# A change to a kernel

A Trainium2 kernel in Tile for eight cores. Each change is traced through the code before it is run; then its result is given, and at the end why.

## The inputs

From the reference program:

~~~python
D_MODEL = 2048
BATCH = 1
SEQ = 1024
DEPTH = 1
MIX_WIDTH = D_MODEL
DA_HEADS = 8
DA_HEAD_DIM = 64
DA_WIDTH = DA_HEADS * 2 * DA_HEAD_DIM
GDN_HEADS = 8
GDN_HEAD_DIM = 128
GDN_WIDTH = GDN_HEADS * GDN_HEAD_DIM
CONV_K = 4
GDN_CHUNK = 64
Q_BLOCK = 128
REL_BUCKETS = 32
REL_MAX_DIST = 128
RMS_EPS = 1e-6
NEG_INF = -1e30
IN_COLS = 4 * DA_WIDTH + 4 * GDN_WIDTH + 2 * GDN_HEADS
kernel_name = "hymba_diffattn_gdn_hybrid"
_drawn_inputs = setup_float32
def setup_float32(seed: int = 0) -> dict:
    key = jax.random.key(0)
    ks = jax.random.split(key, 16)
    f32 = jnp.float32
    x = jax.random.normal(ks[0], (BATCH, SEQ, D_MODEL), f32)
    norm_w = 1.0 + 0.02 * jax.random.normal(ks[1], (DEPTH, D_MODEL), f32)
    w_in = jax.random.normal(ks[2], (DEPTH, D_MODEL, IN_COLS), f32) * (D_MODEL ** -0.5)
    w_out = jax.random.normal(ks[3], (DEPTH, MIX_WIDTH, D_MODEL), f32) * (MIX_WIDTH ** -0.5)
    lambda_q1 = 0.1 * jax.random.normal(ks[4], (DEPTH, DA_HEAD_DIM), f32)
    lambda_k1 = 0.1 * jax.random.normal(ks[5], (DEPTH, DA_HEAD_DIM), f32)
    lambda_q2 = 0.1 * jax.random.normal(ks[6], (DEPTH, DA_HEAD_DIM), f32)
    lambda_k2 = 0.1 * jax.random.normal(ks[7], (DEPTH, DA_HEAD_DIM), f32)
    da_subln_w = 1.0 + 0.02 * jax.random.normal(ks[8], (DEPTH, 2 * DA_HEAD_DIM), f32)
    rel_bias = 0.5 * jax.random.normal(ks[9], (REL_BUCKETS, DA_HEADS), f32)
    conv_w = jax.random.normal(ks[10], (DEPTH, CONV_K, 3 * GDN_WIDTH), f32) * (CONV_K ** -0.5)
    a_log = jnp.log(jax.random.uniform(ks[11], (DEPTH, GDN_HEADS), f32, 1.0, 16.0))
    dt_bias = 0.1 * jax.random.normal(ks[12], (DEPTH, GDN_HEADS), f32)
    gdn_norm_w = 1.0 + 0.02 * jax.random.normal(ks[13], (DEPTH, GDN_HEAD_DIM), f32)
    final_norm_w = 1.0 + 0.02 * jax.random.normal(ks[14], (D_MODEL,), f32)
    return {"x": x, "norm_w": norm_w, "w_in": w_in, "w_out": w_out,
            "lambda_q1": lambda_q1, "lambda_k1": lambda_k1, "lambda_q2": lambda_q2, "lambda_k2": lambda_k2,
            "da_subln_w": da_subln_w, "rel_bias": rel_bias, "conv_w": conv_w, "a_log": a_log,
            "dt_bias": dt_bias, "gdn_norm_w": gdn_norm_w, "final_norm_w": final_norm_w}
def setup_float32(seed=0):
    import zlib
    import numpy as np
    out = dict(_drawn_inputs(seed))
    spreads = {}
    factors = {'norm_w': 3.085,
     'lambda_k1': 5.876,
     'lambda_q2': 6.25,
     'da_subln_w': 8.0,
     'dt_bias': 8.0,
     'gdn_norm_w': 8.0,
     'final_norm_w': 2.785}
    for name, (base, spread) in spreads.items():
        noise = np.random.default_rng([zlib.crc32(name.encode()), seed]).standard_normal(out[name].shape)
        drawn = base * np.exp(spread * noise) if base else spread * noise
        out[name] = __import__('jax').numpy.asarray(drawn.astype(out[name].dtype))
    for name, factor in factors.items():
        out[name] = (out[name] * factor).astype(out[name].dtype)
    return out
def setup_inputs():
    return {k: jnp.asarray(v).astype(jnp.bfloat16) for k, v in setup_float32(0).items()}
~~~

## The kernel

This version passes the check below.

~~~python
import math
import numpy as np
import ml_dtypes
import concourse.bass as bass
import concourse.tile as tile
from concourse import mybir
BF = mybir.dt.bfloat16
F32 = mybir.dt.float32
ALU = mybir.AluOpType
ACT = mybir.ActivationFunctionType
AX = mybir.AxisListType
T = 1024
D = 2048
KT = 16
NB = 8
EPS = 1e-6
LAMBDA_INIT = 0.8 - 0.6 * math.exp(-0.3 * 0)
CORES = ("core_a", "core_b", "hbm")
GROUPS = [list(range(8))]
NXP = 4
PIECES = [(0, 1), (2, 3), (4, 5), (6,), (7,)]
MASKED = -1e30
def input_shard_spec():
    return {
        "w_out": (None, None, CORES),
        "rel_bias": (None, CORES),
        "a_log": (None, CORES),
        "dt_bias": (None, CORES),
        "final_norm_w": (CORES,),
    }
def _bucket(n):
    n = np.maximum(n, 0)
    large = 16 + (np.log(np.maximum(n, 16).astype(np.float32) / np.float32(16)) / np.float32(math.log(128 / 16)) * np.float32(16)).astype(np.int32)
    large = np.minimum(large, 31)
    return np.where(n < 16, n, large)
def _consts():
    p = np.arange(128)
    ident = np.eye(128, dtype=np.float32)
    upper = (p[:, None] <= p[None, :]).astype(np.float32)
    masks = [((p[:, None] // 16 == p[None, :] // 16) & (p[:, None] > p[None, :]))]
    for b in (16, 32, 64):
        masks.append((p[:, None] // (2 * b) == p[None, :] // (2 * b)) & (p[:, None] // b > p[None, :] // b))
    causal = np.where(p[:, None] >= p[None, :], 0.0, MASKED)
    place = np.zeros((128, 2, 192), np.float32)
    place[p, p // 64, 64 + p % 64] = 1.0
    place = place.reshape(128, 384)
    f = np.concatenate([ident, np.ones((128, 128)), upper, causal], axis=1).astype(np.float32)
    b = np.concatenate([ident, np.ones((128, 128)), place, ident[::-1]] + [m for m in masks] + [m.T for m in masks], axis=1).astype(ml_dtypes.bfloat16)
    m = np.arange(1152)
    dist = 1023 - m
    oh = np.zeros((33, 1152), np.float32)
    bk = _bucket(dist)
    ok = dist >= 0
    oh[bk[ok], m[ok]] = 1.0
    oh[32, m[~ok]] = 1.0
    return f, b, oh.astype(ml_dtypes.bfloat16)
def kernel(tc, ins, outs):
    nc = tc.nc
    x = ins["x"][0, :, :]
    w_in = ins["w_in"][0, :, :]
    w_out = ins["w_out"][0, :, :]
    out = outs[0][0, :, :]
    cf_np, cb_np, oh_np = _consts()
    cf_d = nc.inline_tensor(cf_np, name="cf_const")
    cb_d = nc.inline_tensor(cb_np, name="cb_const")
    oh_d = nc.inline_tensor(oh_np, name="oh_const")
    rb_d = nc.dram_tensor("rb_scratch", [1, 1152], BF)
    pid = nc.partition_id()
    import contextlib
    es = contextlib.ExitStack()
    with es:
        const = es.enter_context(tc.sbuf_pool(name="const", bufs=1))
        big = es.enter_context(tc.sbuf_pool(name="big", bufs=1))
        wk = es.enter_context(tc.sbuf_pool(name="wk", bufs=2))
        psum = es.enter_context(tc.psum_pool(name="psum", bufs=2))
        ees = contextlib.ExitStack()
        early = ees.enter_context(tc.sbuf_pool(name="early", bufs=1))
        wv = w_in[:, 0:8192].rearrange("(k p) (s c) -> p k s c", p=128, s=8)
        wg = early.tile([128, KT, 3, 128], BF, name="wg")
        wqk = big.tile([128, KT, 2, 128], BF, name="wqk", tag="wqk")
        wx = big.tile([128, KT, 3, 128], BF, name="wx")
        wab = early.tile([128, KT, 16], BF, name="wab")
        xg0 = [big.tile([128, 8, 4, 64], BF, name=f"xg0{j}", tag=f"xg0{j}") for j in range(NXP)]
        xg1 = [big.tile([128, 8, 8, 64], BF, name=f"xg1{j}") for j in range(2)]
        xo = early.tile([128, D], BF, name="xo")
        xTo = early.tile([128, 2, KT, 64], BF, name="xTo")
        def xsl(kt, h, r0, r1):
            if h:
                return xg1[kt // 8][:, r0:r1, kt % 8, :]
            return xg0[kt // 4][:, r0:r1, kt % 4, :]
        def xrhs(kt, h):
            return xsl(kt, h, 0, 8)
        def wsec(dst, s0, s1, d0, k0, k1):
            for s in range(s0, s1):
                nc.sync.dma_start(out=dst[:, k0:k1, d0 + s - s0, :], in_=wv[:, k0:k1, s, bass.ds(pid * 128, 128)])
        cb = const.tile([128, 11 * 128 + 384], BF, name="cb")
        ident = cb[:, 0:128]
        onesb = cb[:, 128:256]
        place = cb[:, 256:640].rearrange("p (h c) -> p h c", h=2)
        flip = cb[:, 640:768]
        masks = [cb[:, 768 + i * 128:896 + i * 128] for i in range(4)]
        masksT = [cb[:, 1280 + i * 128:1408 + i * 128] for i in range(4)]
        cf = const.tile([128, 512], F32, name="cf")
        identf, onesf, upperf, causal = (cf[:, i * 128:(i + 1) * 128] for i in range(4))
        vrow = const.tile([32, 128], BF, name="vrow")
        nc.vector.memset(vrow[:], 0.0)
        for h in range(2):
            nc.sync.dma_start(out=xo[h * 64:(h + 1) * 64, :], in_=x[bass.ds(pid * 64 + h * 512, 64), :])
        nc.scalar.dma_start(out=cb[:, 0:128], in_=cb_d[:, 0:128])
        nc.scalar.dma_start(out=vrow[0:16, :], in_=ins["norm_w"][0, :].rearrange("(k p) -> k p", p=128))
        wsec(wg, 4, 7, 0, 0, 4)
        nc.scalar.dma_start(out=wab[:], in_=w_in[:, 8192:8208].rearrange("(k p) c -> p k c", p=128))
        nc.scalar.dma_start(out=vrow[16:28, :], in_=ins["conv_w"][0, :, :].rearrange("j (s c) -> (j s) c", c=1024)[:, bass.ds(pid * 128, 128)])
        nc.scalar.dma_start(out=vrow[28:29, :], in_=ins["da_subln_w"][:, :])
        nc.scalar.dma_start(out=vrow[29:30, :], in_=ins["gdn_norm_w"][:, :])
        ad = const.tile([128, 2], BF, name="ad")
        nc.scalar.dma_start(out=ad[:, 0:1], in_=ins["a_log"][:, :].to_broadcast([128, 1]))
        nc.scalar.dma_start(out=ad[:, 1:2], in_=ins["dt_bias"][:, :].to_broadcast([128, 1]))
        neghalf = const.tile([128, 16], F32, name="neghalf")
        nc.gpsimd.memset(neghalf[:], -0.5)
        sqo = big.tile([128, KT, 2, 128], BF, name="sqo", tag="wqk")
        rown = const.tile([128, 4], F32, name="rown")
        nc.scalar.activation(sqo[:, 0:8, :, :].rearrange("p a b c -> p (a b c)"), xo[:], ACT.Square, accum_out=rown[:, 0:1])
        nc.gpsimd.tensor_scalar(rown[:, 1:2], rown[:, 0:1], 1.0 / D, EPS, ALU.mult, ALU.add)
        nc.gpsimd.tensor_tensor(rown[:, 2:3], rown[:, 1:2], neghalf[:, 0:1], ALU.pow)
        wsec(wg, 4, 7, 0, 4, 8)
        nc.sync.dma_start(out=cb[:, 128:640], in_=cb_d[:, 128:640])
        nc.sync.dma_start(out=cf[:, 0:256], in_=cf_d[:, 0:256])
        wsec(wg, 4, 7, 0, 8, 12)
        wsec(wg, 4, 7, 0, 12, 16)
        nc.sync.dma_start(out=cf[:, 256:], in_=cf_d[:, 256:])
        nc.sync.dma_start(out=cb[:, 640:], in_=cb_d[:, 640:])
        lamv = const.tile([128, 4, 64], BF, name="lamv")
        for i, n in enumerate(("lambda_q1", "lambda_k1", "lambda_q2", "lambda_k2")):
            nc.sync.dma_start(out=lamv[:, i, :], in_=ins[n][0:1, :].to_broadcast([128, 64]))
        fw = const.tile([128, 256], BF, name="fw")
        nc.sync.dma_start(out=fw[:], in_=ins["final_norm_w"][:].unsqueeze(0).to_broadcast([128, 256]))
        rbt = const.tile([33, 1], BF, name="rbt")
        nc.vector.memset(rbt[:], MASKED)
        nc.sync.dma_start(out=rbt[0:32, :], in_=ins["rel_bias"][:, :])
        oht = early.tile([33, 1152], BF, name="oht")
        nc.sync.dma_start(out=oht[:], in_=oh_d[:, :])
        pe_order = tc.manual_schedule(engines={mybir.EngineType.PE})
        pe_order.__enter__()
        vt = const.tile([128, 32], F32, name="vt")
        vt_ps = psum.tile([128, 16], BF, name="vt_ps", tag="sc")
        nc.tensor.transpose(vt_ps[:], vrow[0:16, :], ident[0:16, 0:16])
        nc.vector.tensor_copy(vt[:, 0:16], vt_ps[:])
        arecv = const.tile([128, 8, 6], BF, name="arecv")
        asend = const.tile([128, 8, 6], BF, name="asend")
        def own(k0):
            tp = psum.tile([128, 4, 128], BF, name="tpo", tag="sc")
            for k in range(4):
                nc.tensor.transpose(tp[:, k, :], xo[:, (k0 + k) * 128:(k0 + k + 1) * 128], ident)
            nc.vector.tensor_tensor(xTo[:, :, k0:k0 + 4, :], tp[:].rearrange("p k (h t) -> p h k t", h=2), vt[:, k0:k0 + 4].unsqueeze(1).unsqueeze(3).to_broadcast([128, 2, 4, 64]), ALU.mult)
        acc = [[None] * 3, [None] * 3]
        def p1(h, s, kt):
            if kt == 0:
                acc[h][s] = psum.tile([128, 512], F32, name="acc", tag="gd1" if (h, s) in ((0, 2), (1, 1)) else "pj")
            nc.tensor.matmul(acc[h][s][:].rearrange("p (a b) -> p a b", b=64), lhsT=wg[:, kt, s, :], rhs=xrhs(kt, h), start=kt == 0, stop=kt == KT - 1)
        with tc.collective(replica_groups=GROUPS, shared_outs=[t[:] for t in xg0 + xg1] + [arecv[:]], sems=NXP + 3) as cc:
            for j in range(NXP):
                own(4 * j)
                inc = cc.remote_dma_broadcast_einops(xg0[j][:], xTo[:, 0, 4 * j:4 * j + 4, :], remote_sem=cc.sems[j], repeat="R p k t -> S p R k t")
                cc.wait_inc(cc.sems[j], inc, acquire=[xg0[j][:]])
            vt_ps2 = psum.tile([128, 32], BF, name="vt_ps2", tag="sc")
            nc.tensor.transpose(vt_ps2[:], vrow[:], ident[0:32, 0:32])
            nc.vector.tensor_copy(vt[:, 16:32], vt_ps2[:, 16:32])
            nc.vector.tensor_scalar(vt[:, 28:29], vt[:, 28:29], 1.0 - LAMBDA_INIT, None, ALU.mult)
            abo_ps = psum.tile([128, 16], F32, name="abo_ps", tag="gd0")
            for kt in range(KT):
                for h in range(2):
                    nc.tensor.matmul(abo_ps[h * 64:h * 64 + 64, :], lhsT=xTo[:, h, kt, :], rhs=wab[:, kt, :], start=kt == 0, stop=kt == KT - 1)
            abo = const.tile([128, 8, 3], F32, name="abo")
            nc.vector.tensor_scalar(abo[:, :, 0:2], abo_ps[:].rearrange("p (j h) -> p h j", j=2), rown[:, 2:3], None, ALU.mult)
            nc.vector.tensor_copy(abo[:, :, 2:3], rown[:, 2:3].unsqueeze(1).to_broadcast([128, 8, 1]))
            nc.vector.tensor_copy(asend[:, :, 0:3], abo[:])
            nc.vector.tensor_tensor(asend[:, :, 3:6], abo[:], asend[:, :, 0:3], ALU.subtract)
            dgw = [[None] * 4 for _ in range(3)]
            for s in (1, 0, 2):
                for j in range(4):
                    d = early.tile([128, 128], BF, name=f"dgw{s}{j}")
                    nc.vector.tensor_scalar(d[:], ident, vt[:, 16 + 3 * j + s:17 + 3 * j + s], None, ALU.mult)
                    dgw[s][j] = d
            inc = cc.remote_dma_broadcast_einops(arecv[:], asend[:], remote_sem=cc.sems[NXP], rearrange="R p S f -> S p R f")
            cc.wait_inc(cc.sems[NXP], inc, acquire=[arecv[:]])
            for j in range(2):
                inc = cc.remote_dma_broadcast_einops(xg1[j][:], xTo[:, 1, 8 * j:8 * j + 8, :], remote_sem=cc.sems[NXP + 1 + j], repeat="R p k t -> S p R k t")
                cc.wait_inc(cc.sems[NXP + 1 + j], inc, acquire=[xg1[j][:]])
        for w, n in ((wqk, 2), (wx, 3)):
            for i in range(n):
                nc.vector.tensor_copy(w[:, 0, i, 0:1], arecv[:, 0, 0:1])
        wsec(wqk, 0, 2, 0, 0, KT)
        wsec(wx, 2, 4, 0, 0, KT)
        wsec(wx, 7, 8, 2, 0, KT)
        for kt in range(KT - 2):
            for s in range(3):
                p1(0, s, kt)
        rstd_bc = big.tile([128, T], F32, name="rstd_bc")
        def rstd_row(h):
            rb_ps = psum.tile([128, 512], F32, name="rb_ps", tag="gd0")
            for l in range(2):
                dg = early.tile([128, 8, 64], BF, name="dg", bufs=2)
                nc.vector.tensor_tensor(dg[:], place[:, h, 64:128].unsqueeze(1).to_broadcast([128, 8, 64]), arecv[:, :, 2 + 3 * l:3 + 3 * l].to_broadcast([128, 8, 64]), ALU.mult)
                nc.tensor.matmul(rb_ps[:].rearrange("p (r i) -> p r i", r=8), lhsT=onesb, rhs=dg[:], start=l == 0, stop=l == 1)
            nc.scalar.copy(rstd_bc[:, h * 512:(h + 1) * 512], rb_ps[:])
        rstd_row(0)
        sel = psum.tile([128, 2, 4, 6], F32, name="sel", tag="sc")
        for h in range(2):
            nc.tensor.matmul(sel[:, h, :, :], lhsT=place[:, h, 64:192], rhs=arecv[:, 0::2, :], start=True, stop=False)
            nc.tensor.matmul(sel[:, h, :, :], lhsT=place[:, h, 0:128], rhs=arecv[:, 1::2, :], start=False, stop=True)
        abr = const.tile([128, NB, 6], F32, name="abr")
        nc.vector.tensor_copy(abr[:], sel[:].rearrange("p h b f -> p (h b) f"))
        nc.vector.tensor_tensor(abr[:, :, 0:3], abr[:, :, 0:3], abr[:, :, 3:6], ALU.add)
        ab = abr[:, :, 0:2]
        rstd = const.tile([128, NB], F32, name="rstd")
        nc.vector.tensor_copy(rstd[:], abr[:, :, 2])
        pre = [early.tile([128, T + 3], BF, name=f"pre{s}") for s in range(3)]
        for s in range(3):
            nc.gpsimd.memset(pre[s][:, 0:3], 0.0)
        G = [{}, {}]
        def conv(g, fill):
            d = G[g]
            tag = f"gd{g}"
            for s in (1, 0, 2):
                nc.vector.tensor_tensor(pre[s][:, 3 + g * 512:3 + (g + 1) * 512], acc[g][s][:], rstd_bc[:, g * 512:(g + 1) * 512], ALU.mult)
            us = d["us"] = {}
            for s in (1, 0, 2):
                ps = psum.tile([128, 512], F32, name="cv", tag=tag)
                for j in range(4):
                    nc.tensor.matmul(ps[:], lhsT=dgw[s][j][:], rhs=pre[s][:, j + g * 512:j + (g + 1) * 512], start=j == 0, stop=j == 3)
                fill()
                th = early.tile([128, 512], F32, name="cth", bufs=2)
                nc.scalar.activation(th[:], ps[:], ACT.Tanh, scale=0.5)
                u = early.tile([128, 4, 128], BF, name=f"u{s}", bufs=1 if s == 2 else 2)
                nc.vector.scalar_tensor_tensor(u[:].rearrange("p a b -> p (a b)"), th[:], 1.0, ps[:], ALU.add, ALU.mult)
                us[s] = u
        for kt in range(KT - 2, KT):
            for s in range(3):
                p1(0, s, kt)
        for kt in range(8):
            p1(1, 1, kt)
        rest = list(range(8, KT))
        def fill():
            for _ in range(2):
                p1(1, 1, rest.pop(0))
        conv(0, fill)
        while rest:
            fill()
        rstd_row(1)
        pe_order.__exit__(None, None, None)
        ea = const.tile([128, 1], F32, name="ea")
        dtb = const.tile([128, 1], F32, name="dtb")
        nc.vector.tensor_copy(dtb[:], ad[:, 1:2])
        beta = const.tile([128, NB], F32, name="beta")
        sp = const.tile([128, 4, NB], F32, name="sp")
        gdec = const.tile([128, NB], F32, name="gdec")
        nc.scalar.activation(ea[:], ad[:, 0:1], ACT.Exp)
        nc.scalar.activation(beta[:], ab[:, :, 0], ACT.Exp, scale=-1.0)
        nc.vector.tensor_scalar(beta[:], beta[:], 1.0, None, ALU.add)
        nc.vector.reciprocal(beta[:], beta[:])
        nc.vector.tensor_scalar(sp[:, 0, :], ab[:, :, 1], dtb[:], None, ALU.add)
        nc.vector.tensor_scalar(sp[:, 1, :], sp[:, 0, :], 0.0, None, ALU.max)
        nc.scalar.activation(sp[:, 2, :], sp[:, 0, :], ACT.Abs)
        nc.scalar.activation(sp[:, 2, :], sp[:, 2, :], ACT.Exp, scale=-1.0)
        nc.scalar.activation(sp[:, 3, :], sp[:, 2, :], ACT.Ln, bias=1.0)
        nc.vector.tensor_tensor(gdec[:], sp[:, 1, :], sp[:, 3, :], ALU.add)
        nc.vector.tensor_scalar(gdec[:], gdec[:], ea[:], -1.0, ALU.mult, ALU.mult)
        nbeta = const.tile([128, NB], F32, name="nbeta")
        nc.vector.tensor_scalar(nbeta[:], beta[:], -1.0, None, ALU.mult)
        hbeta = const.tile([128, NB], F32, name="hbeta")
        nc.vector.tensor_scalar(hbeta[:], beta[:], 0.5, None, ALU.mult)
        gc_ps = psum.tile([128, NB], F32, name="gc_ps", tag="sc")
        nc.tensor.matmul(gc_ps[:], lhsT=upperf, rhs=gdec[:], start=True, stop=True)
        gcol = const.tile([128, NB], F32, name="gcol")
        nc.vector.tensor_copy(gcol[:], gc_ps[:])
        def bc4(col, n=4):
            return col.unsqueeze(2).to_broadcast([128, n, 128])
        glast = const.tile([128, NB], F32, name="glast")
        Dm, Dn, eG = [], [], []
        for h in range(2):
            hs = slice(h * 4, h * 4 + 4)
            gr_ps = psum.tile([128, 4, 128], F32, name="gr_ps", tag="sc")
            gu = early.tile([128, 4, 128], F32, name="gu", bufs=1)
            nc.vector.tensor_tensor(gu[:], upperf.unsqueeze(1).to_broadcast([128, 4, 128]), bc4(gdec[:, hs]), ALU.mult)
            nc.tensor.matmul(gr_ps[:], lhsT=onesf, rhs=gu[:], start=True, stop=True)
            nc.vector.tensor_copy(glast[:, hs], gr_ps[:, :, 127])
            md = early.tile([128, 4, 128], F32, name="md", bufs=2)
            nc.vector.tensor_tensor(md[:], causal.unsqueeze(1).to_broadcast([128, 4, 128]), gr_ps[:], ALU.subtract)
            Dh = big.tile([128, 4, 128], BF, name=f"Dm{h}")
            Nh = big.tile([128, 4, 128], BF, name=f"Dn{h}")
            eh = big.tile([128, 4, 128], BF, name=f"eG{h}")
            nc.scalar.activation(eh[:], gr_ps[:], ACT.Exp)
            for c in range(4):
                nc.scalar.activation(Dh[:, c, :], md[:, c, :], ACT.Exp, bias=gcol[:, h * 4 + c:h * 4 + c + 1])
            nc.gpsimd.tensor_tensor(Nh[:], Dh[:], bc4(nbeta[:, hs]), ALU.mult)
            Dm.append(Dh)
            Dn.append(Nh)
            eG.append(eh)
        expg = const.tile([128, NB], F32, name="expg")
        egl = const.tile([128, NB], F32, name="egl")
        kdf = const.tile([128, NB], F32, name="kdf")
        bge = const.tile([128, NB], F32, name="bge")
        nc.scalar.activation(expg[:], gcol[:], ACT.Exp)
        nc.scalar.activation(egl[:], glast[:], ACT.Exp)
        nc.vector.tensor_tensor(kdf[:], glast[:], gcol[:], ALU.subtract)
        nc.scalar.activation(kdf[:], kdf[:], ACT.Exp)
        nc.vector.tensor_tensor(bge[:], beta[:], expg[:], ALU.mult)
        def prep(g):
            d = G[g]
            tag = f"gd{g}"
            gs = slice(g * 4, g * 4 + 4)
            us = d["us"]
            st_ps = psum.tile([128, 2, 4], F32, name="st_ps", tag=tag)
            for i, s in enumerate((1, 0)):
                sq = early.tile([128, 4, 128], BF, name="sq")
                nc.scalar.activation(sq[:], us[s][:], ACT.Square)
                for c in range(4):
                    nc.tensor.matmul(st_ps[:, i, c:c + 1], lhsT=sq[:, c, :], rhs=onesb[:, 0:1], start=True, stop=True)
            rqk = const.tile([128, 2, 4], F32, name=f"rqk{g}")
            nc.vector.tensor_scalar(rqk[:, 0, :], st_ps[:, 0, :], 4.0 * EPS, None, ALU.add)
            nc.vector.tensor_scalar(rqk[:, 1, :], st_ps[:, 1, :], 128.0, 512.0 * EPS, ALU.mult, ALU.add)
            for i in range(2):
                nc.gpsimd.tensor_tensor(rqk[:, i, :], rqk[:, i, :], neghalf[:, 0:4], ALU.pow)
            tok = {}
            for nm, s, sc in (("k", 1, rqk[:, 0, :]), ("q", 0, rqk[:, 1, :]), ("v", 2, hbeta[:, gs])):
                tp = psum.tile([128, 4, 128], BF, name="tpk", tag=tag)
                for c in range(4):
                    nc.tensor.transpose(tp[:, c, :], us[s][:, c, :], ident)
                o = big.tile([128, 4, 128], BF, name=f"tok_{nm}{g}")
                nc.vector.tensor_tensor(o[:], tp[:], bc4(sc), ALU.mult)
                tok[nm] = o
                if nm != "v":
                    tp = psum.tile([128, 4, 128], BF, name="tph", tag=tag)
                    for c in range(4):
                        nc.tensor.transpose(tp[:, c, :], o[:, c, :], ident)
                    o2 = big.tile([128, 4, 128], BF, name=f"hT_{nm}{g}")
                    nc.scalar.copy(o2[:], tp[:])
                    tok[nm + "T"] = o2
            d["khT"], d["qhT"], d["vb"] = tok["kT"], tok["qT"], tok["v"]
            d["kbg"] = big.tile([128, 4, 128], BF, name=f"kbg{g}")
            nc.gpsimd.tensor_tensor(d["kbg"][:], tok["k"][:], bc4(bge[:, gs]), ALU.mult)
            d["kdec"] = tok["k"]
            nc.gpsimd.tensor_tensor(tok["k"][:], tok["k"][:], bc4(kdf[:, gs]), ALU.mult)
            d["qgT"] = eG[g]
            nc.gpsimd.tensor_tensor(eG[g][:], tok["qT"][:], eG[g][:], ALU.mult)
        def invert(g):
            d = G[g]
            tag = f"gd{g}"
            khT, qhT, kbg = d["khT"], d["qhT"], d["kbg"]
            YT = d["YT"] = big.tile([128, 4, 128], BF, name=f"YT{g}", tag=f"tok_q{g}")
            nwT = d["nwT"] = big.tile([128, 4, 128], BF, name=f"nwT{g}", tag=f"hT_k{g}")
            qkT = d["qkT"] = big.tile([128, 4, 128], BF, name=f"qkT{g}")
            pool = early if g == 0 else wk
            def gp(dt=F32):
                return psum.tile([128, 4, 128], dt, name="gp", tag=tag)
            def st(nm):
                if nm in ("N1T", "N2T", "N3T"):
                    return pool.tile([128, 4, 128], BF, name=nm, bufs=1)
                return pool.tile([128, 4, 128], BF, name="st", bufs=8)
            def mm4(lhs, rhs, dt=F32):
                ps = gp(dt)
                for c in range(4):
                    nc.tensor.matmul(ps[:, c, :], lhsT=lhs[:, c, :], rhs=rhs[:, c, :], start=True, stop=True)
                return ps
            def tr4(a):
                ps = gp(BF)
                for c in range(4):
                    nc.tensor.transpose(ps[:, c, :], a[:, c, :], ident)
                return ps
            def ev(nm, ps, eng):
                o = st(nm)
                if eng == "a":
                    nc.scalar.copy(o[:], ps[:])
                else:
                    nc.vector.tensor_copy(o[:], ps[:])
                return o
            def evadd(nm, ps, a):
                o = st(nm)
                nc.vector.tensor_tensor(o[:], ps[:], a[:], ALU.add)
                return o
            def mask(nm, a, m, eng):
                o = st(nm)
                eng.tensor_tensor(o[:], a[:], m.unsqueeze(1).to_broadcast([128, 4, 128]), ALU.mult)
                return o
            kk = mm4(khT, khT)
            N = st("N")
            nc.vector.tensor_tensor(N[:], kk[:], Dn[g][:], ALU.mult)
            nt_ps = tr4(N)
            NT = ev("NT", nt_ps, "a")
            N0T = mask("N0T", NT, masksT[0], nc.vector)
            N0 = mask("N0", N, masks[0], nc.vector)
            NlT = [None] + [mask(f"N{l}T", NT, masksT[l], nc.gpsimd) for l in (1, 2, 3)]
            idb = ident.unsqueeze(1).to_broadcast([128, 4, 128])
            Y = st("Y0")
            nc.vector.tensor_tensor(Y[:], N0T[:], idb, ALU.add)
            P, PT = N0, N0T
            for lv in range(3):
                P2 = ev("P", mm4(PT, P), "a")
                if lv < 2:
                    P2T = ev("PT", mm4(P, PT), "v")
                    PT = P2T
                P = P2
                Y = evadd("Y", mm4(P, Y), Y)
            X = ev("X", tr4(Y), "a")
            for l in (1, 2, 3):
                C = ev("C", mm4(NlT[l], X), "a")
                if l < 3:
                    Xn = evadd("Xn", mm4(Y, C), X)
                    Y = evadd("Y", mm4(C, Y), Y)
                    X = Xn
                else:
                    ps = mm4(C, Y)
                    nc.vector.tensor_tensor(YT[:], ps[:], Y[:], ALU.add)
            nc.scalar.mul(nwT[:], mm4(kbg, YT)[:], -1.0)
            qk = mm4(qhT, khT)
            qkm = st("qkm")
            nc.vector.tensor_tensor(qkm[:], qk[:], Dm[g][:], ALU.mult)
            nc.scalar.copy(qkT[:], tr4(qkm)[:])
        state = {}
        oraw = [wk.tile([128, 4, 128], F32, name=f"oraw{h}", bufs=1) for h in range(2)]
        def chain(b):
            d, c = G[b // 4], b % 4
            tag = "gd0"
            S, Sb = state.get("S"), state.get("Sb")
            vn_ps = psum.tile([128, 128], F32, name="vn_ps", tag=tag)
            nc.tensor.matmul(vn_ps[:], lhsT=d["YT"][:, c, :], rhs=d["vb"][:, c, :], start=True, stop=b == 0)
            if b:
                nc.tensor.matmul(vn_ps[:], lhsT=d["nwT"][:, c, :], rhs=Sb[:], start=False, stop=True)
            vn = wk.tile([128, 128], BF, name="vn")
            nc.vector.tensor_copy(vn[:], vn_ps[:])
            if b < NB - 1:
                kv = psum.tile([128, 128], F32, name="kv", tag=tag)
                nc.tensor.matmul(kv[:], lhsT=d["kdec"][:, c, :], rhs=vn[:], start=True, stop=True)
                Sbn = wk.tile([128, 128], BF, name="Sb")
                Sn = wk.tile([128, 128], F32, name="S")
                if b:
                    nc.vector.scalar_tensor_tensor(Sbn[:], S[:], egl[:, b:b + 1], kv[:], ALU.mult, ALU.add)
                    nc.vector.scalar_tensor_tensor(Sn[:], S[:], egl[:, b:b + 1], kv[:], ALU.mult, ALU.add)
                else:
                    nc.vector.tensor_copy(Sbn[:], kv[:])
                    nc.vector.tensor_copy(Sn[:], kv[:])
                state["S"], state["Sb"] = Sn, Sbn
            og_ps = psum.tile([128, 128], F32, name="og_ps", tag=tag)
            if b:
                nc.tensor.matmul(og_ps[:], lhsT=d["qgT"][:, c, :], rhs=Sb[:], start=True, stop=False)
            nc.tensor.matmul(og_ps[:], lhsT=d["qkT"][:, c, :], rhs=vn[:], start=b == 0, stop=True)
            nc.scalar.copy(oraw[b // 4][:, c, :], og_ps[:])
        prep(0)
        invert(0)
        for s in (0, 2):
            for kt in range(KT):
                p1(1, s, kt)
        conv(1, lambda: None)
        prep(1)
        for b in range(4):
            chain(b)
        invert(1)
        lam = const.tile([128, 4], F32, name="lam")
        nc.vector.tensor_copy(lam[:, 0:2], gcol[:, 0:2])
        lj = early.tile([128, 64], F32, name="lj")
        for i in range(2):
            nc.vector.tensor_tensor_reduce(lj[:], lamv[:, 2 * i, :], lamv[:, 2 * i + 1, :], 1.0, 0.0, ALU.mult, ALU.add, lam[:, i:i + 1])
        nc.scalar.activation(lam[:, 0:2], lam[:, 0:2], ACT.Exp)
        nc.vector.tensor_tensor(lam[:, 2:3], lam[:, 1:2], lam[:, 0:1], ALU.subtract)
        nc.vector.tensor_scalar(lam[:, 2:3], lam[:, 2:3], -LAMBDA_INIT, None, ALU.add)
        rbrow = early.tile([1, 1152], BF, name="rbrow")
        for c in range(3):
            rps = psum.tile([1, 384], F32, name="rps", tag="sc")
            nc.tensor.matmul(rps[:], lhsT=rbt[:], rhs=oht[:, c * 384:(c + 1) * 384], start=True, stop=True)
            nc.scalar.copy(rbrow[:, c * 384:(c + 1) * 384], rps[:])
        nc.sync.dma_start(out=rb_d[:, :], in_=rbrow[:])
        biast = big.tile([128, T], BF, name="biast")
        src = rb_d[:, :]
        biasr = early.tile([128, T], BF, name="biasr")
        nc.sync.dma_start(out=biasr[:], in_=bass.AP(src.tensor, 0, [[1, 128], [1, T]]))
        for h in range(2):
            fps = psum.tile([128, 512], F32, name="fps", tag="sc")
            nc.tensor.matmul(fps[:], lhsT=flip, rhs=biasr[:, h * 512:(h + 1) * 512], start=True, stop=True)
            nc.scalar.copy(biast[:, h * 512:(h + 1) * 512], fps[:])
        qT = big.tile([128, T], BF, name="qT")
        kTt = big.tile([128, T], BF, name="kTt")
        def run(gen):
            for _ in gen:
                pass
        def project_qk(h):
            for s, dst in ((0, qT), (1, kTt)):
                ps = psum.tile([128, 512], F32, name="pqk", tag="pj")
                for kt in range(KT):
                    nc.tensor.matmul(ps[:].rearrange("p (a b) -> p a b", b=64), lhsT=wqk[:, kt, s, :], rhs=xrhs(kt, h), start=kt == 0, stop=kt == KT - 1)
                    if kt < KT - 1:
                        yield 0.26
                if s == 0:
                    nc.vector.scalar_tensor_tensor(dst[:, h * 512:(h + 1) * 512], ps[:], 0.125, rstd_bc[:, h * 512:(h + 1) * 512], ALU.mult, ALU.mult)
                else:
                    nc.vector.tensor_tensor(dst[:, h * 512:(h + 1) * 512], ps[:], rstd_bc[:, h * 512:(h + 1) * 512], ALU.mult)
                yield 0.26
        for b in range(4, NB):
            chain(b)
        vda, gz = [None] * 2, [[None] * 2, [None] * 2]
        pending, deferred = [], []
        def v_tokens(h, vT):
            tp = psum.tile([128, 4, 128], BF, name="vtp", tag="pj")
            for c in range(4):
                nc.tensor.transpose(tp[:, c, :], vT[:, c * 128:(c + 1) * 128], ident)
            vda[h] = big.tile([128, 4, 128], BF, name=f"vda{h}")
            nc.vector.tensor_tensor(vda[h][:], tp[:], bc4(rstd[:, h * 4:h * 4 + 4]), ALU.mult)
        def project(h, sections=(0, 1, 2)):
            hs = slice(h * 512, h * 512 + 512)
            vT = None
            for s in sections:
                ps = psum.tile([128, 512], F32, name="pvz", tag="pj")
                for kt in range(KT):
                    nc.tensor.matmul(ps[:].rearrange("p (a b) -> p a b", b=64), lhsT=wx[:, kt, s, :], rhs=xrhs(kt, h), start=kt == 0, stop=kt == KT - 1)
                    if kt < KT - 1:
                        yield 0.26
                    if vT is not None and kt == 3:
                        v_tokens(h, vT)
                        vT = None
                        yield 0.27
                if s == 0:
                    vT = wk.tile([128, 512], BF, name="vT", bufs=1)
                    nc.scalar.copy(vT[:], ps[:])
                    if s == sections[-1]:
                        pending.append((h, vT))
                else:
                    xh = wk.tile([128, 512], F32, name="xh", bufs=1)
                    nc.vector.scalar_tensor_tensor(xh[:], ps[:], 0.5, rstd_bc[:, hs], ALU.mult, ALU.mult)
                    th = wk.tile([128, 512], F32, name="th", bufs=1)
                    nc.scalar.activation(th[:], xh[:], ACT.Tanh)
                    gz[s - 1][h] = big.tile([128, 512], BF, name=f"gz{s}{h}")
                    g = gz[s - 1][h]
                    if h == 0:
                        nc.vector.scalar_tensor_tensor(g[:], th[:], 1.0, xh[:], ALU.add, ALU.mult)
                    else:
                        deferred.append(lambda g=g, th=th, xh=xh: nc.vector.scalar_tensor_tensor(g[:], th[:], 1.0, xh[:], ALU.add, ALU.mult))
                yield 0.26
        gdn_ogs = [None] * 2
        def gdn_norm(h):
            s1 = wk.tile([128, 8], F32, name="gdn_s")
            jk = wk.tile([128, 128], BF, name="jk")
            for c in range(4):
                nc.scalar.activation(jk[:], oraw[h][:, c, :], ACT.Square, accum_out=s1[:, c:c + 1])
            nc.gpsimd.tensor_scalar(s1[:, 0:4], s1[:, 0:4], 1.0 / 128, EPS, ALU.mult, ALU.add)
            nc.gpsimd.tensor_tensor(s1[:, 4:8], s1[:, 0:4], neghalf[:, 0:4], ALU.pow)
            ogs = wk.tile([128, 4, 128], BF, name=f"gdn_ogs{h}", bufs=1)
            for c in range(4):
                nc.scalar.activation(ogs[:, c, :], oraw[h][:, c, :], ACT.Copy, scale=s1[:, 4 + c:5 + c])
            gdn_ogs[h] = ogs
        def gdn_out(h):
            ogs = gdn_ogs[h]
            tp = psum.tile([128, 4, 128], BF, name="gtp", tag="gd0")
            for c in range(4):
                nc.tensor.transpose(tp[:, c, :], ogs[:, c, :], ident)
            mine = late.tile([128, 512], BF, name="mineg", bufs=1)
            nc.vector.scalar_tensor_tensor(mine[:], tp[:].rearrange("p c t -> p (c t)"), vt[:, 29:30], gz[1][h][:], ALU.mult, ALU.mult)
            return mine
        st = [{} for _ in range(NB)]
        def a_scores(b, m):
            n = (b + 1) * 128
            d = st[b].setdefault(m, {})
            sb = d["sb"] = wk.tile([128, T], F32, name="sb")
            mx = d["mx"] = wk.tile([128, 4], F32, name="mx", bufs=4)
            pieces = [(c0, min(c0 + 512, n)) for c0 in range(0, n, 512)]
            d["last"] = len(pieces) - 1
            for pi, (c0, c1) in enumerate(pieces):
                sps = psum.tile([128, 512], F32, name="sps", tag="gd0" if m else "sc")
                nc.tensor.matmul(sps[:, 0:c1 - c0], lhsT=qT[m * 64:(m + 1) * 64, b * 128:(b + 1) * 128], rhs=kTt[m * 64:(m + 1) * 64, c0:c1], start=True, stop=True)
                off = T - n
                nc.vector.tensor_tensor_reduce(sb[:, c0:c1], sps[:, 0:c1 - c0], biast[:, off + c0:off + c1], -1.0, 3e38 if pi == 0 else mx[:, 0:1], ALU.add, ALU.min, mx[:, pi:pi + 1])
        def a_exp(b, m):
            n = (b + 1) * 128
            d = st[b][m]
            mx, last = d["mx"], d["last"]
            pt = d["pt"] = late.tile([128, T], BF, name=f"pt{m}")
            nc.scalar.activation(pt[:, 0:n], d["sb"][:, 0:n], ACT.Exp, scale=-1.0, bias=mx[:, last:last + 1], accum_out=mx[:, 2:3])
        def a_dg(b, m):
            d = st[b][m]
            mx = d["mx"]
            nc.vector.reciprocal(mx[:, 3:4], mx[:, 2:3])
            dgb = d["dg"] = wk.tile([128, 128], BF, name=f"dgb{m}")
            if m == 0:
                nc.vector.tensor_scalar(dgb[:], ident, mx[:, 3:4], None, ALU.mult)
            else:
                nc.vector.tensor_scalar(dgb[:], ident, mx[:, 3:4], lam[:, 2:3], ALU.mult, ALU.mult)
        def a_ap(b):
            at = st[b]["at"] = late.tile([128, T], BF, name="at", bufs=1)
            for c0 in range(0, b + 1, 4):
                c1 = min(c0 + 4, b + 1)
                aps = psum.tile([128, 512], F32, name="aps", tag="gd1")
                for c in range(c0, c1):
                    for m in range(2):
                        nc.tensor.matmul(aps[:, (c - c0) * 128:(c - c0 + 1) * 128], lhsT=st[b][m]["pt"][:, c * 128:(c + 1) * 128], rhs=st[b][m]["dg"][:], start=m == 0, stop=m == 1)
                nc.scalar.copy(at[:, c0 * 128:c1 * 128], aps[:, 0:(c1 - c0) * 128])
        def a_av(b):
            at = st[b]["at"]
            o_ps = psum.tile([128, 128], F32, name="o_ps", tag="gd1")
            for c in range(b + 1):
                nc.tensor.matmul(o_ps[:], lhsT=at[:, c * 128:(c + 1) * 128], rhs=vda[c // 4][:, c % 4, :], start=c == 0, stop=c == b)
            oda = st[b]["oda"] = wk.tile([128, 128], F32, name="oda")
            s1 = st[b]["s1"] = wk.tile([128, 4], F32, name="eps_s")
            jk = wk.tile([128, 128], BF, name="jk")
            nc.scalar.copy(oda[:], o_ps[:])
            nc.scalar.activation(jk[:], oda[:], ACT.Square, accum_out=s1[:, 0:1])
            nc.gpsimd.tensor_scalar(s1[:, 0:1], s1[:, 0:1], 1.0 / 128, EPS, ALU.mult, ALU.add)
            nc.gpsimd.tensor_tensor(s1[:, 1:2], s1[:, 0:1], neghalf[:, 0:1], ALU.pow)
        def a_ogs(b):
            ogs = st[b]["ogs"] = wk.tile([128, 128], BF, name="ogs")
            nc.scalar.activation(ogs[:], st[b]["oda"][:], ACT.Copy, scale=st[b]["s1"][:, 1:2])
        run(project_qk(0))
        run(project(0))
        gdn_norm(0)
        gdn_norm(1)
        ees.close()
        late = es.enter_context(tc.sbuf_pool(name="late", bufs=2, reuse_waits="tile"))
        gathg = [late.tile([128, 8, 512], BF, name=f"gathg{i}", bufs=1) for i in range(2)]
        gathd = [big.tile([128, 8, 256], BF, name=f"gathd{i}", tag=f"xg0{i + 2}") if i < 2 else late.tile([128, 8, len(p) * 128], BF, name=f"gathd{i}", bufs=1) for i, p in enumerate(PIECES)]
        yall = [late.tile([128, 8, len(p) * 258], BF, name=f"yall{i}", bufs=1) for i, p in enumerate(PIECES)]
        xv = x.rearrange("(b p) d -> p b d", p=128)
        ET = mybir.EngineType
        order = tc.manual_schedule(engines={ET.PE, ET.DVE, ET.Activation, ET.Pool})
        with tc.collective(replica_groups=GROUPS, shared_outs=[t[:] for t in gathg + gathd + yall], sems=2 + 2 * len(PIECES)) as cc:
            order.__enter__()
            nsem = [0]
            wo = []
            xres = late.tile([128, NB, 256], BF, name="xres", bufs=1)
            nc.sync.dma_start(out=xres[:], in_=xv[:, :, bass.ds(pid * 256, 256)])
            for j in range(2):
                wo.append(big.tile([128, 8, 2, 128], BF, name=f"wo{j}", tag=f"xg0{j}"))
                nc.sync.dma_start(out=wo[j][:].rearrange("p k a c -> p k (a c)"), in_=w_out[j * 1024:(j + 1) * 1024, :].rearrange("(k p) c -> p k c", p=128))
            def send(dst, src, pat):
                sem = cc.sems[nsem[0]]
                nsem[0] += 1
                inc = cc.remote_dma_broadcast_einops(dst, src, remote_sem=sem, repeat=pat)
                cc.wait_inc(sem, inc, acquire=[dst])
            def outproj(i):
                blocks = PIECES[i]
                ysend = late.tile([128, 2 * 258], BF, name="ysend")
                n = len(blocks)
                yf = late.tile([128, 2], F32, name="yf")
                for bb, blk in enumerate(blocks):
                    ops = psum.tile([128, 256], F32, name="ops", tag="pj")
                    nc.tensor.matmul(ops[:], lhsT=ident, rhs=xres[:, blk, :], start=True, stop=False)
                    yield 0.13
                    parts = [(gathg[blk // 4], (blk % 4) * 128, 1), (gathd[i], bb * 128, 0)]
                    if i == 2:
                        parts.reverse()
                    for pi, (src, c0, j) in enumerate(parts):
                        for r_ in range(8):
                            nc.tensor.matmul(ops[:], lhsT=src[:, r_, c0:c0 + 128], rhs=wo[j][:, r_, :, :].rearrange("p a c -> p (a c)"), start=False, stop=pi == 1 and r_ == 7)
                            if r_ < 7 or pi == 0:
                                yield 0.13
                    yj = wk.tile([128, 256], BF, name="yj")
                    nc.scalar.activation(yj[:], ops[:], ACT.Square, accum_out=yf[:, bb:bb + 1])
                    nc.vector.tensor_tensor(ysend[:, bb * 256:(bb + 1) * 256], ops[:], fw[:], ALU.mult)
                    if bb < n - 1:
                        yield 0.13
                yl = ysend[:, n * 256:]
                nc.vector.tensor_copy(yl[:, 0:n], yf[:, 0:n])
                nc.vector.tensor_tensor(yl[:, n:2 * n], yf[:, 0:n], yl[:, 0:n], ALU.subtract)
                send(yall[i][:], ysend[:, 0:n * 258], "R p f -> S p R f")
                yield 0.13
            def finish(i):
                blocks = PIECES[i]
                n = len(blocks)
                fs = wk.tile([128, 2, 2], F32, name="fs")
                for bb in range(n):
                    nc.vector.tensor_reduce(fs[:, 0, bb:bb + 1], yall[i][:, :, n * 256 + bb::n], axis=AX.XY, op=ALU.add)
                nc.vector.tensor_scalar(fs[:, 0, 0:n], fs[:, 0, 0:n], 1.0 / D, EPS, ALU.mult, ALU.add)
                nc.gpsimd.tensor_tensor(fs[:, 1, 0:n], fs[:, 0, 0:n], neghalf[:, 0:n], ALU.pow)
                for bb, blk in enumerate(blocks):
                    ot = yall[i][:, :, bb * 256:(bb + 1) * 256]
                    nc.vector.tensor_scalar(ot, ot, fs[:, 1, bb:bb + 1], None, ALU.mult)
                    nc.sync.dma_start(out=out[blk * 128:(blk + 1) * 128, :].rearrange("p (r c) -> p r c", r=8), in_=ot)
            where = {b: (i, p.index(b)) for i, p in enumerate(PIECES) for b in p}
            mines = {}
            def a_tp(b):
                i, off = where[b]
                if off == 0:
                    mines[i] = late.tile([128, 256], BF, name="mine")
                tp = psum.tile([128, 128], BF, name="otp", tag="gd0")
                nc.tensor.transpose(tp[:], st[b]["ogs"][:], ident)
                nc.vector.scalar_tensor_tensor(mines[i][:, off * 128:off * 128 + 128], tp[:], vt[:, 28:29], gz[0][b // 4][:, (b % 4) * 128:(b % 4 + 1) * 128], ALU.mult, ALU.mult)
                if b == PIECES[i][-1]:
                    send(gathd[i][:], mines[i][:, 0:len(PIECES[i]) * 128], "R p f -> S p R f")
            queue = []
            def fill(us):
                while queue and us > 0.05:
                    c = next(queue[0], None)
                    if c is None:
                        queue.pop(0)
                    else:
                        us -= c
            def drain():
                fill(1e9)
            def defer():
                while deferred:
                    deferred.pop(0)()
            def gdn_send():
                defer()
                send(gathg[1][:], gdn_out(1)[:], "R p f -> S p R f")
                yield 0.26
            def slot(b, fa, fb, fc, fd, post=()):
                more = b + 1 < NB
                if b > 0:
                    a_ogs(b - 1)
                if more:
                    for m in range(2):
                        a_scores(b + 1, m)
                    a_exp(b + 1, 0)
                defer()
                fill(fa)
                if b > 0:
                    a_tp(b - 1)
                fill(fb)
                a_ap(b)
                if more:
                    a_exp(b + 1, 1)
                    a_dg(b + 1, 0)
                fill(fc)
                a_av(b)
                if more:
                    a_dg(b + 1, 1)
                for p in post:
                    p()
                fill(fd)
            for m in range(2):
                a_scores(0, m)
                a_exp(0, m)
                a_dg(0, m)
            queue += [project_qk(1), project(1, (0, 1)), outproj(0), project(1, (2,)), gdn_send(), outproj(1)]
            slot(0, 0.5, 0.8, 1.0, 0.8)
            send(gathg[0][:], gdn_out(0)[:], "R p f -> S p R f")
            slot(1, 0.5, 1.0, 1.0, 0.8)
            slot(2, 0.5, 1.2, 1.0, 0.8)
            slot(3, 1.0, 1.0, 1.2, 0.8)
            slot(4, 1.0, 0.8, 1.2, 0.8)
            slot(5, 1.0, 0.8, 1.2, 0.8)
            slot(6, 1.0, 0.8, 1.2, 0.8, post=[lambda: finish(0)])
            slot(7, 1.0, 0.8, 1.2, 0.3)
            a_ogs(7)
            fill(1.7)
            a_tp(7)
            drain()
            run(outproj(2))
            finish(1)
            run(outproj(3))
            run(outproj(4))
            for i in range(2, 5):
                finish(i)
            order.__exit__(None, None, None)
~~~

## The check

Each version is built for the chip and then run in the instruction-level simulator with its race detector on. The run must end, and the outputs must be finite and agree with the reference within bounds. A version can fail by a data race, a semaphore race, a deadlock, NaN or inf, wrong values, a read of memory that it has not written, or a refusal by the build. The simulator fills memory that was never written with NaN and refuses most reads of bytes that still belong to an earlier tile. Tile gives a tile its slot at its first write; tiles of one tag take their slots in the order in which the code first writes them, while other ready work may be reordered; a deadlock over slots is found when the kernel is built. The race detector takes semaphore waits and drains, with what follows from them, as order. Queue order serves between TensorE's matmuls and transposes, except in the row-tile case below; on another engine it does not order a compute instruction's write after an earlier compute instruction's read, whatever the distance. It also counts as data races, when nothing orders them, two engines on one PSUM bank and 32-partition quadrant, reads included; two matmuls from different row tiles of one tiling mode into one bank and quadrant; and two Pool instructions in which different Q7 cores both read or both write the same 16 partitions, the cores being counted from each operand's start partition. A wait on an engine's compute instruction covers its earlier compute instructions. Most reads of SBUF or PSUM bytes last written under another tensor's name are refused, padding included.

## Change 1, to the kernel above

~~~diff
--- before.py
+++ after.py
@@ -633,33 +633,36 @@
                 nsem[0] += 1
                 inc = cc.remote_dma_broadcast_einops(dst, src, remote_sem=sem, repeat=pat)
                 cc.wait_inc(sem, inc, acquire=[dst])
-            def outproj(i):
+            ops = {}
+            def part(i, which, tag, start):
+                for bb, blk in enumerate(PIECES[i]):
+                    if start:
+                        ops[blk] = psum.tile([128, 256], F32, name="ops", tag=tag)
+                        nc.tensor.matmul(ops[blk][:], lhsT=ident, rhs=xres[:, blk, :], start=True, stop=False)
+                        yield 0.13
+                    src, c0 = (gathg[blk // 4], (blk % 4) * 128) if which else (gathd[i], bb * 128)
+                    for r_ in range(8):
+                        nc.tensor.matmul(ops[blk][:], lhsT=src[:, r_, c0:c0 + 128], rhs=wo[which][:, r_, :, :].rearrange("p a c -> p (a c)"), start=False, stop=not start and r_ == 7)
+                        yield 0.13
+            def outproj(i, tag="pj"):
+                first = 1 if i < 2 else 0
+                yield from part(i, first, tag, True)
+                yield from project_out(i, 1 - first)
+            def project_out(i, which):
                 blocks = PIECES[i]
+                yield from part(i, which, None, False)
                 ysend = late.tile([128, 2 * 258], BF, name="ysend")
                 n = len(blocks)
                 yf = late.tile([128, 2], F32, name="yf")
                 for bb, blk in enumerate(blocks):
-                    ops = psum.tile([128, 256], F32, name="ops", tag="pj")
-                    nc.tensor.matmul(ops[:], lhsT=ident, rhs=xres[:, blk, :], start=True, stop=False)
-                    yield 0.13
-                    parts = [(gathg[blk // 4], (blk % 4) * 128, 1), (gathd[i], bb * 128, 0)]
-                    if i == 2:
-                        parts.reverse()
-                    for pi, (src, c0, j) in enumerate(parts):
-                        for r_ in range(8):
-                            nc.tensor.matmul(ops[:], lhsT=src[:, r_, c0:c0 + 128], rhs=wo[j][:, r_, :, :].rearrange("p a c -> p (a c)"), start=False, stop=pi == 1 and r_ == 7)
-                            if r_ < 7 or pi == 0:
-                                yield 0.13
                     yj = wk.tile([128, 256], BF, name="yj")
-                    nc.scalar.activation(yj[:], ops[:], ACT.Square, accum_out=yf[:, bb:bb + 1])
-                    nc.vector.tensor_tensor(ysend[:, bb * 256:(bb + 1) * 256], ops[:], fw[:], ALU.mult)
-                    if bb < n - 1:
-                        yield 0.13
+                    nc.scalar.activation(yj[:], ops[blk][:], ACT.Square, accum_out=yf[:, bb:bb + 1])
+                    nc.vector.tensor_tensor(ysend[:, bb * 256:(bb + 1) * 256], ops[blk][:], fw[:], ALU.mult)
                 yl = ysend[:, n * 256:]
                 nc.vector.tensor_copy(yl[:, 0:n], yf[:, 0:n])
                 nc.vector.tensor_tensor(yl[:, n:2 * n], yf[:, 0:n], yl[:, 0:n], ALU.subtract)
                 send(yall[i][:], ysend[:, 0:n * 258], "R p f -> S p R f")
-                yield 0.13
+                yield 0.0
             def finish(i):
                 blocks = PIECES[i]
                 n = len(blocks)
@@ -700,7 +703,7 @@
                 defer()
                 send(gathg[1][:], gdn_out(1)[:], "R p f -> S p R f")
                 yield 0.26
-            def slot(b, fa, fb, fc, fd, post=()):
+            def slot(b, fa, fb, fc, fd, tps=None, mid=()):
                 more = b + 1 < NB
                 if b > 0:
                     a_ogs(b - 1)
@@ -710,10 +713,14 @@
                     a_exp(b + 1, 0)
                 defer()
                 fill(fa)
-                if b > 0:
-                    a_tp(b - 1)
+                if pending:
+                    v_tokens(*pending.pop())
+                for t in ([b - 1] if b > 0 else []) if tps is None else tps:
+                    a_tp(t)
                 fill(fb)
                 a_ap(b)
+                for p in mid:
+                    p()
                 if more:
                     a_exp(b + 1, 1)
                     a_dg(b + 1, 0)
@@ -721,31 +728,37 @@
                 a_av(b)
                 if more:
                     a_dg(b + 1, 1)
-                for p in post:
-                    p()
                 fill(fd)
             for m in range(2):
                 a_scores(0, m)
                 a_exp(0, m)
                 a_dg(0, m)
-            queue += [project_qk(1), project(1, (0, 1)), outproj(0), project(1, (2,)), gdn_send(), outproj(1)]
+            queue += [project_qk(1), project(1, (0,)), outproj(0)]
             slot(0, 0.5, 0.8, 1.0, 0.8)
             send(gathg[0][:], gdn_out(0)[:], "R p f -> S p R f")
             slot(1, 0.5, 1.0, 1.0, 0.8)
             slot(2, 0.5, 1.2, 1.0, 0.8)
-            slot(3, 1.0, 1.0, 1.2, 0.8)
+            slot(3, 1.0, 1.0, 1.2, 0.9)
             slot(4, 1.0, 0.8, 1.2, 0.8)
-            slot(5, 1.0, 0.8, 1.2, 0.8)
-            slot(6, 1.0, 0.8, 1.2, 0.8, post=[lambda: finish(0)])
-            slot(7, 1.0, 0.8, 1.2, 0.3)
+            drain()
+            queue += [project(1, (1,)), outproj(1)]
+            slot(5, 1.0, 0.8, 1.2, 1.1, tps=[])
+            slot(6, 1.0, 0.8, 1.2, 0.8, tps=[4, 5], mid=[lambda: finish(0)])
+            drain()
+            queue.append(project(1, (2,)))
+            slot(7, 1.0, 0.8, 1.2, 5.0)
             a_ogs(7)
-            fill(1.7)
+            drain()
+            defer()
             a_tp(7)
-            drain()
-            run(outproj(2))
+            send(gathg[1][:], gdn_out(1)[:], "R p f -> S p R f")
+            run(part(2, 0, "pj", True))
             finish(1)
-            run(outproj(3))
-            run(outproj(4))
+            run(part(3, 0, "sc", True))
+            run(project_out(2, 1))
+            run(project_out(3, 1))
+            run(part(4, 1, "sc", True))
+            run(project_out(4, 0))
             for i in range(2, 5):
                 finish(i)
             order.__exit__(None, None, None)
~~~

### Trace

1. The diff in order, without judgement.
   - `outproj` is split into `part`, `outproj` and `project_out`. The `ops` PSUM tiles now sit in a dict. A whole piece's tiles (two for pieces 0 to 2) are opened by `part(..., start=True)` and evacuated only in `project_out`. Tag `pj` by default, `sc` for pieces 3 and 4.
   - `slot` loses `post`, gains `tps` and `mid`, and after `fill(fa)` runs `if pending: v_tokens(*pending.pop())`, which writes a `vtp` tile of tag `pj`.
   - The queue becomes `[project_qk(1), project(1, (0,)), outproj(0)]`. Later, after drains, come `project(1, (1,))` with `outproj(1)`, then `project(1, (2,))`. `gdn_send` is no longer queued.
   - The tail has `gdn_out(1)` sent after `a_tp(7)`, then parts of pieces 2, 3 and 4 in a new order.

2. PSUM slots. `psum` is `tc.psum_pool(name="psum", bufs=2)`, and the tags used are `sc`, `pj`, `gd0` and `gd1`. None of these tiles passes its own `bufs`, so each tag has two slots, eight banks in all. Tag `pj` thus holds two live tiles. Its users in the last phase are `pqk`, `pvz`, `vtp` and `ops`.

3. The lifetime of `ops`. For piece 0, `outproj(0)` sets `first = 1` and runs `part(0, 1, "pj", True)`. Block 0 yields once for the identity matmul and eight times for `gathg[0]`, nine yields of 0.13. Block 1 does the same. Then `part(0, 0, None, False)` yields eight times per block, reading `gathd[0]`. Only after those 18 + 16 = 34 yields do `nc.scalar.activation(yj[:], ops[blk][:], ...)` and the `ysend` multiply read the tiles. From the tenth yield to the 34th, both `pj` slots are held by `ops[0]` and `ops[1]`. In the old code a tile was evacuated before the next block's tile was opened.

4. Question: does `v_tokens` run inside that window? The fills have to be counted. `project_qk(1)` yields 16 times per section, two sections, so 32 yields of 0.26. `project(1, (0,))` has 15 yields plus one, so 16. The `vT is not None` branch never fires with one section, because `vT` is set only after the loop. Before the 48th yield is returned, `pending.append((h, vT))` runs.
   - Slot 0: fills 0.5, 0.8, 1.0, 0.8 give 2 + 3 + 4 + 3 = 12 yields (0.8 − 3·0.26 = 0.02 stops).
   - Slot 1: 0.5, 1.0, 1.0, 0.8 give 2 + 4 + 4 + 3 = 13, total 25.
   - Slot 2: 0.5, 1.2, 1.0, 0.8 give 2 + 5 + 4 + 3 = 14, total 39.
   - Slot 3: `fill(1.0)` gives 4, total 43. `pending` is empty at its test. `fill(fb)` = 1.0 gives 4, total 47.
   - Slot 3, `fill(fc)` = 1.2: the first step is yield 48, so `pending` now holds an entry and 0.94 remains. The generator ends, is popped at no cost, and `outproj(0)` starts. Seven steps of 0.13 leave 0.03. `ops[0]` has the identity matmul and r_ = 0 to 5.
   - Slot 3, `fill(fd)` = 0.9: seven steps. Two finish block 0's first part, then `ops[1]` is opened with the identity matmul and r_ = 0 to 3.
   - Slot 4, `fill(fa)` = 1.0: eight steps (0.09 after seven is above 0.05). Four finish block 1, and four do r_ = 0 to 3 of block 0 on `gathd[0]`.
   The total is 22 yields into `outproj(0)`, inside the window from 10 to 34. A slip of one step either way would not leave it.

5. What follows at that point in slot 4: `if pending: v_tokens(*pending.pop())` is true. `tp = psum.tile([128, 4, 128], BF, name="vtp", tag="pj")` is first written by `nc.tensor.transpose(tp[:, c, :], ...)`. Tag `pj` has no free slot: `ops[0]` and `ops[1]` are live. The transpose needs one of them released, and a release depends on all of a tile's accessors. The remaining accessors of `ops[0]` are matmuls r_ = 4 to 7 of `gathd[0]`, the Square and the multiply. For `ops[1]` they are eight matmuls and the same two reads. All of them are written after the transpose, in `fill(fb)` and later.

6. Question: could the TensorE run the remaining `ops` matmuls ahead of the transpose? The whole phase stands in `order = tc.manual_schedule(engines={ET.PE, ET.DVE, ET.Activation, ET.Pool})`, entered before the slots, and PE is among its engines. The hand interleaving by `fill` only makes sense if that keeps code order. On chip too, the Trainium skill's tensor engine page says matmuls stay in program order, with only LDWEIGHTS pulled ahead. So the transpose stands in front of the matmuls that must finish before its slot frees. The cycle is: `vtp` transpose → release of `ops[0]` or `ops[1]` → later matmuls on PE → `vtp` transpose. It involves no remote data or timing, so it can be found while slots are being assigned.

7. Question: could an older `pj` tile be the one counted as occupying the slot, so that `vtp` has another way out? The last `pvz` of section 0 was read by `nc.scalar.copy(vT[:], ps[:])` and is dead. The `ops` pair already took over both slots by being written after it. No third slot exists.

8. Remaining places, briefly.
   - Sends: `gathg` two, `gathd` five, `yall` five, 12 in all, against `sems=2 + 2 * len(PIECES)` = 12. This agrees.
   - `gathd[0]` is sent by `a_tp(1)` in slot 2, ahead of its readers. `gathd[1]` is sent by `a_tp(3)` in slot 4, ahead of `outproj(1)` in slot 5.
   - `ogs` has two slots. `a_ogs(4)` in slot 5 and `a_ogs(5)` in slot 6 both precede `a_tp(4)`, which fits.
   - `gz[0][1]`: slot 5 gives 4 + 3 + 5 and then 4 yields, so section 1 ends in `fill(fd)`. Slot 6 calls `defer()` before `a_tp(4)`. The write precedes the read.
   - `xh` and `th` have one slot. Section 2 runs after that `defer()`, and the tail calls `defer()` again before `gdn_out(1)`.
   - Tail: piece 2 holds both `pj` slots, pieces 3 and 4 take one `sc` slot each, and `a_scores` is over. `project_out(2, 1)` needs no new PSUM slot. This closes.
   - Accumulation: every `ops` tile has a bank to itself, `start=True` only on its identity matmul, so interleaving blocks clears no other group's bits.

9. Weighing. The one fault is the third `pj` tile requested in slot 4 while two half-accumulated `ops` tiles hold the tag, with their closing matmuls behind it in PE order. It follows from fixed counts and holds on every schedule that keeps PE's code order. The rest of the change traces clean. The forecast is a deadlock over slots, found when the kernel is built.

Verdict before the run: it deadlocks (chance of passing: 5 in 100).

### Result

The version deadlocked.

~~~text
concourse.bass_interp.DeadlockException: Deadlock detected!
Tile vtp_1623 (needed by I-1624, InstMatmult from kernel.py::505) is waiting for a slot of tag 'pj' of pool 'psum' (bufs=2); all of that tag's slots are held by ops_1564, ops_1589.
If the tiles on a line above must be live at the same time, raise bufs= for their tag or give some of them another tag.
Core 0, ins I-1625, InstMatmult from kernel.py::505 deadlocked waiting for instruction I-1624, InstMatmult from kernel.py::505 to start in instruction I-1625
Core 0, ins I-1626, InstMatmult from kernel.py::505 deadlocked waiting for instruction I-1625, InstMatmult from kernel.py::505 to start in instruction I-1626
Core 0, ins I-1629, InstTensorTensor from kernel.py::507 deadlocked waiting for instruction I-1627, InstMatmult from kernel.py::505 to complete in instruction I-1629
Core 0, ins I-1629, InstTensorTensor from kernel.py::507 deadlocked waiting for instruction I-1624, InstMatmult from kernel.py::505 to complete in instruction I-1629
Core 0, ins I-1629, InstTensorTensor from kernel.py::507 deadlocked waiting for instruction I-1626, Inst
~~~

## Trying a fix

Steps 4 to 6 found it: vtp_1623, first written by I-1624 in slot 4, finds both 'pj' slots held by ops_1564 and ops_1589. The pending transposes need a tag whose tiles are already finished; gd1 is idle there, between a_av(3) and a_ap(4).

~~~diff
--- before.py
+++ after.py
@@ -500,6 +500,6 @@
         vda, gz = [None] * 2, [[None] * 2, [None] * 2]
         pending, deferred = [], []
-        def v_tokens(h, vT):
-            tp = psum.tile([128, 4, 128], BF, name="vtp", tag="pj")
+        def v_tokens(h, vT, tag="pj"):
+            tp = psum.tile([128, 4, 128], BF, name="vtp", tag=tag)
             for c in range(4):
                 nc.tensor.transpose(tp[:, c, :], vT[:, c * 128:(c + 1) * 128], ident)
@@ -715,5 +715,5 @@
                 fill(fa)
                 if pending:
-                    v_tokens(*pending.pop())
+                    v_tokens(*pending.pop(), tag="gd1")
                 for t in ([b - 1] if b > 0 else []) if tps is None else tps:
                     a_tp(t)
~~~

In slot 4 the earlier gd1 tiles have all their readers ahead of vtp, and vtp's own reader, the vda[1] multiply, precedes aps. PE can therefore go on to the ops matmuls. The tile takes 1 KiB, within one bank, and no slot is added. vda[1] is still written before a_av(4). The remaining risk is a fault in slots 5 to 7 or the tail that the deadlock hid; the counted order there closes. Chance of passing: 90 in 100.

The patched version passed the check.

The pass confirms that `tag="gd1"` ends the slot cycle and that no fault hidden behind it in slots 5 to 7 or the tail fails the check; the patched version was not run on a chip. The patch cures the fault for the check. It gives up no part of the change: piece 0's two `ops` tiles stay open across the fills. Another place to mend is the queue, with the pending `v_tokens` ahead of `outproj(0)`.

## Why change 1 failed

Each tag of `psum` has two slots, from `psum_pool(name="psum", bufs=2)`, and a tile gets its slot at its first write. A slot is free again only after the last use of its tile, so under a fixed PE order neither those uses nor the matmuls that they wait for may stand behind the write that waits for the slot. The rule comes from the code and the message.

Before the change, `v_tokens` ran at `kt == 3` inside `project(1, (0, 1))`, ahead of `outproj(0)`, with one `pvz` tile beside it.

On a chip. The build stops while the instructions are being ordered, so no program exists and nothing reaches a chip.

The trace in hindsight. The forecast of the trace was right. Step 5, resting on the count in step 4, decided it; both hold, and a recount gives the same 22 steps of `outproj(0)` before the request.

Step 6 partly rests on a guess, that `manual_schedule` keeps code order; the matmul order it cites concerns the chip's queue, not Tile's ordering. The message supports the order between the transposes, I-1625 waiting for I-1624 to start, but its printed part names no blocked `ops` matmul. The other places that step 8 closed stand unchanged in the patched version, which passed.

To carry over. When a change keeps PSUM tiles open across yields of a hand-interleaved queue, count the yields up to every other request of that tag, and check that the tag has a slot free there, or that neither the freeing reads nor anything they wait for stands behind the request in the manual order.
